# A change to a kernel

A Trainium2 kernel in raw Bass. Each change is traced through the code before it is run; then its result is given, and at the end why.

## The inputs

From the reference program:

~~~python
D_MODEL = 1024
BATCH = 1
SEQ = 512
DEPTH = 1
DEC_BATCH = 8
DEC_SEQ = 4
PAST_LEN = 1024
PAGE_SIZE = 128
HEAD_DIM = 64
N_Q_HEADS = 8
N_KV_HEADS = 2
Q_PER_KV = N_Q_HEADS // N_KV_HEADS
WINDOW = 128
ATTN_BLOCK = 128
ATTN_WIDTH = N_Q_HEADS * HEAD_DIM
KV_WIDTH = N_KV_HEADS * HEAD_DIM
CONV_WIDTH = D_MODEL // 4
CONV_K = 3
N_MEM = 256
N_MEM_HEADS = 4
MEM_WIDTH = N_MEM_HEADS * HEAD_DIM
MIX_WIDTH = ATTN_WIDTH + CONV_WIDTH + MEM_WIDTH
IN_WIDTH = ATTN_WIDTH + 2 * KV_WIDTH + 3 * CONV_WIDTH + MEM_WIDTH
N_EXPERTS = 32
TOP_K = 4
D_FF = D_MODEL
SWIGLU_LIMIT = 7.0
SWIGLU_ALPHA = 1.702
MOE_BLOCK = 128
EPS = 1e-5
ATTN_SCALE = HEAD_DIM ** -0.5
kernel_name = "hybrid_swa_shortconv_memxattn_moe_step"
_drawn_inputs = setup_inputs
def setup_inputs(seed: int = 0) -> dict:
    key = jax.random.key(seed)
    ks = jax.random.split(key, 24)
    f32 = jnp.float32
    win_len = min(WINDOW, PAST_LEN)
    def nrm(k, shape, scale):
        return jax.random.normal(k, shape, f32) * scale
    return {
        'x_prompt': nrm(ks[0], (BATCH, SEQ, D_MODEL), 1.0),
        'x_sample': nrm(ks[1], (DEC_BATCH, DEC_SEQ, D_MODEL), 1.0),
        'mem_prompt': nrm(ks[2], (BATCH, N_MEM, D_MODEL), 1.0),
        'cache_win_k': nrm(ks[3], (DEPTH, DEC_BATCH, win_len, N_KV_HEADS, HEAD_DIM), 1.0),
        'cache_win_v': nrm(ks[4], (DEPTH, DEC_BATCH, win_len, N_KV_HEADS, HEAD_DIM), 1.0),
        'state_conv': nrm(ks[5], (DEPTH, DEC_BATCH, CONV_K - 1, CONV_WIDTH), 1.0),
        'cache_mem_k': nrm(ks[6], (DEPTH, DEC_BATCH, N_MEM, N_MEM_HEADS, HEAD_DIM), 1.0),
        'cache_mem_v': nrm(ks[7], (DEPTH, DEC_BATCH, N_MEM, N_MEM_HEADS, HEAD_DIM), 1.0),
        'g_attn_norm': 1.0 + nrm(ks[8], (DEPTH, D_MODEL), 0.01),
        'w_in': nrm(ks[9], (DEPTH, D_MODEL, IN_WIDTH), D_MODEL ** -0.5),
        'conv_w': nrm(ks[10], (DEPTH, CONV_K, CONV_WIDTH), CONV_K ** -0.5),
        'attn_sinks': nrm(ks[11], (DEPTH, N_Q_HEADS), 0.5),
        'g_mem_norm': 1.0 + nrm(ks[12], (DEPTH, D_MODEL), 0.01),
        'w_mem_kv': nrm(ks[13], (DEPTH, D_MODEL, 2 * MEM_WIDTH), D_MODEL ** -0.5),
        'g_mix_out': 1.0 + nrm(ks[14], (DEPTH, MIX_WIDTH), 0.01),
        'w_out': nrm(ks[15], (DEPTH, MIX_WIDTH, D_MODEL), MIX_WIDTH ** -0.5),
        'g_ffn_norm': 1.0 + nrm(ks[16], (DEPTH, D_MODEL), 0.01),
        'w_router': nrm(ks[17], (DEPTH, D_MODEL, N_EXPERTS), D_MODEL ** -0.5),
        'b_router': nrm(ks[18], (DEPTH, N_EXPERTS), 0.01),
        'w_gate_up': nrm(ks[19], (DEPTH, N_EXPERTS, D_MODEL, 2 * D_FF), D_MODEL ** -0.5),
        'b_gate_up': nrm(ks[20], (DEPTH, N_EXPERTS, 2 * D_FF), 0.01),
        'w_down': nrm(ks[21], (DEPTH, N_EXPERTS, D_FF, D_MODEL), D_FF ** -0.5),
        'b_down': nrm(ks[22], (DEPTH, N_EXPERTS, D_MODEL), 0.01),
        'g_final': 1.0 + nrm(ks[23], (D_MODEL,), 0.01),
    }
def setup_inputs(seed=0):
    import zlib
    import numpy as np
    out = dict(_drawn_inputs(seed))
    spreads = {}
    factors = {'g_mem_norm': 2.885, 'b_gate_up': 8.0, 'b_down': 8.0, 'g_final': 5.795}
    for name, (base, spread) in spreads.items():
        noise = np.random.default_rng([zlib.crc32(name.encode()), seed]).standard_normal(out[name].shape)
        drawn = base * np.exp(spread * noise) if base else spread * noise
        out[name] = __import__('jax').numpy.asarray(drawn.astype(out[name].dtype))
    for name, factor in factors.items():
        out[name] = (out[name] * factor).astype(out[name].dtype)
    return out
~~~

## The kernel

This version passes the check below. Parts that the changes do not touch are left out, as marked.

~~~python
from contextlib import ExitStack
import numpy as np
import concourse.bass as bass
from concourse import mybir
F32 = mybir.dt.float32
F32R = mybir.dt.float32r
I32 = mybir.dt.int32
U32 = mybir.dt.uint32
ALU = mybir.AluOpType
ACT = mybir.ActivationFunctionType
AX = mybir.AxisListType
P = 128
# ... lines 13 to 21 left out
NE, TOPK = 32, 4
# ... lines 23 to 25 left out
ROWS = [P, P, P, P, NSM]
# ... lines 27 to 29 left out
EXTRA = 20
FROM_TABLE = 10
TOP_KEY = 32768
UB = 4
NCH = 6
CHW = 4096
HALVES = 2 * NCH
# ... lines 37 to 39 left out
assert NE % UB == 0 and EXTRA % UB == 0 and HALVES % HBUF == 0
BLOCKS = -(-NT // CAP)
assert EXTRA >= (NT * TOPK) // CAP
_C = {}
_n = 0
for _name, _w in (("ident", P), ("tri", P), ("ones", P), ("dist", 256), ("slot", CAP),
                  ("tokid", NTT), ("sel", 8), ("valid", NTT), ("iota", NE), ("blk", EXTRA),
# ... lines 47 to 50 left out
def constants():
# ... lines 52 to 77 left out
    put("blk", np.arange(EXTRA)[None, :])
# ... lines 79 to 82 left out
def build(nc, x_prompt, x_sample, mem_prompt, cache_win_k, cache_win_v, win_kT, mem_kT, cache_mem_v,
# ... lines 84 to 87 left out
    with ctx:
# ... lines 89 to 98 left out
        def sem(name):
            if name not in sems:
                sems[name] = ctx.enter_context(nc.semaphore(name))
            return sems[name]
# ... lines 103 to 128 left out
        eid_i = sb("eid_i", EXTRA + 1, I32)
# ... lines 130 to 196 left out
        NVC = NE + EXTRA + 2
# ... lines 198 to 207 left out
        nbig = max(NTT * TOPK, EXTRA) * NE
# ... lines 209 to 259 left out
        def counted(n):
            return n if isinstance(n, int) and n < FROM_TABLE else n - (NE - FROM_TABLE)
        def wait(eng, name, value):
            if not isinstance(value, int) or value > 0:
# ... lines 264 to 279 left out
        HALF_UNITS = [1 if kind in ("sswa", "smem") else 2 for kind, n, nh, w in UNITS]
# ... lines 281 to 324 left out
        def half_at(i, last):
            if i < HALVES:
                return (SEQ_LAST if last else SEQ)[i]
            return SEQ[i - HALVES][0] + 1, SEQ[i - HALVES][1]
        def place(n, i):
            return n * HALVES + (2 + i)
# ... lines 331 to 333 left out
        def _(sp):
# ... lines 335 to 407 left out
                    sp.wait_ge(sem("st_out"), 16 * N_OUT_STORES)
                    for q in range(3):
                        load_chunk(0, q)
                sp.wait_ge(sem("h_part"), 6 * (j + 1) if j < 4 else 26)
                if j + 2 < 4:
                    load_x(j + 2)
                sp.dma_start(y_tbl[j * P:j * P + ROWS[j], :], hrow[0:ROWS[j], j % 2, :]).then_inc(sem(f"st_h{j % 2}"), 16)
                sp.wait_ge(sem("hn_ready"), j + 1 if j < NTT - 1 else NTT + 1)
                sp.dma_start(hn_tbl[j * P:j * P + ROWS[j], :], hnr[0:ROWS[j], j % 2, :]).then_inc(sem(f"st_hn{j % 2}"), 16)
            sp.wait_ge(sem("lg_pe"), NTT)
            sp.wait_ge(sem("sq_pe"), NTT)
            for par, n in ((0, 3), (1, 2)):
                sp.wait_ge(sem(f"st_h{par}"), 16 * n)
                sp.wait_ge(sem(f"st_hn{par}"), 16 * n)
            sp.wait_ge(sem("gathered"), 16)
            sp.wait_ge(sem("group_pe"), 2)
            for q in range(3, 6):
                load_chunk(0, q)
            sp.wait_ge(sem("route_ready"), 1)
            flag = sp.value_load(flag_i[0:1, 0:1], min_val=0, max_val=1)
            def biases_in(m, expert, part):
                sp.wait_ge(sem("spare_bias_in"), m * 6 + (2 * part - 3))
                load_biases(expert, part)
            def refill(q, expert, used):
                sp.wait_ge(sem("w_used"), used)
                load_chunk(expert, q)
            def refills(n):
                for q in (1, 2):
                    refill(q, n + 1, n * HALVES + (2 * q + 2))
                biases_in(n + 1, n + 1, 2)
                for q in (3, 4):
                    refill(q, n + 1, n * HALVES + (2 * q + 2))
                biases_in(n + 2, n + 2, 0)
                refill(0, n + 2, n * HALVES + HALVES)
                biases_in(n + 2, n + 2, 1)
                refill(5, n + 1, n * HALVES + HALVES + 2)
# ... lines 444 to 446 left out
            for n in range(2 * UB):
                refills(n)
                if n == 2 * UB - 1:
                    sp.wait_ge(sem("table"), 16 * NTT * TOPK)
                    sp.dma_start(slot_sb[0:CAP], slot_tbl.rearrange("(s e) c -> s e c", e=NE)).then_inc(sem("ld_cst"), 16)
            with sp.Fori(2, NE // UB - 1) as it:
                for u in range(UB):
                    refills(it * UB + u)
# ... lines 455 to 457 left out
            for q in (1, 2):
                refill(q, n + 1, n * HALVES + (2 * q + 2))
            biases_in(n + 1, n + 1, 2)
            for q in (3, 4):
                refill(q, n + 1, n * HALVES + (2 * q + 2))
            refill(5, n + 1, n * HALVES + HALVES + 2)
# ... lines 464 to 473 left out
            sp.wait_ge(sem("w_used"), (NE - 1) * HALVES + 4)
# ... lines 475 to 478 left out
            with sp.If(flag > 0):
# ... lines 480 to 484 left out
                refill(0, e, n * HALVES + HALVES)
                refill(1, e, (NE - 1) * HALVES + 4)
                refill(2, e, (NE - 1) * HALVES + 6)
                with sp.Fori(0, EXTRA // UB) as it:
                    for u in range(UB):
                        n = it * UB + (NE + u)
                        e = sp.value_load(eid_i[0:1, bass.ds(it * UB + u, 1)], min_val=0, max_val=NE - 1)
                        refill(3, e, n * HALVES - 4)
                        refill(4, e, n * HALVES - 2)
                        f = sp.value_load(eid_i[0:1, bass.ds(it * UB + (u + 1), 1)], min_val=0, max_val=NE - 1)
                        refill(0, f, n * HALVES + 2)
                        biases_in(n + 1, f, 0)
                        refill(5, e, n * HALVES + 2)
                        refill(1, f, n * HALVES + 4)
                        refill(2, f, n * HALVES + 6)
                        biases_in(n + 1, f, 2)
                        biases_in(n + 1, f, 1)
                sp.wait_ge(sem("w_used"), (NE + EXTRA) * HALVES + 2)
                sp.wait_ge(sem("w_low"), (NE + EXTRA) * HALVES + 4)
                for q in range(2):
                    sp.wait_ge(sem(f"chunk{q}"), 16 * (NE + EXTRA + 1))
                sp.dma_start(gfin, g_final.rearrange("(a n) -> a n", a=1).broadcast_to([P, D])).then_inc(sem("ld_gf"), 16)
                sp.wait_ge(sem("scattered"), (NE + EXTRA - 1) * 16)
# ... lines 508 to 511 left out
        def _(pool):
# ... lines 513 to 537 left out
            def bias_rows(n, part):
                pool.wait_ge(sem(("ld_vec_bias0", "ld_mem0_bias1", "ld_mem1_bias2")[part]), n * 16 + 32)
                if not isinstance(n, int):
# ... lines 541 to 552 left out
            for j in range(1, NTT):
# ... lines 554 to 564 left out
                elif j == 2:
# ... lines 566 to 571 left out
            def slots(n, k):
                wait(pool, "info_pe", counted(n) - 1)
                nc.gpsimd.tensor_copy(rv[:, k % 2], rv_all[:, bass.ds(n, 1)].rearrange("p o j c -> p (o j) c")).then_inc(sem("rv_ready"), 1)
                pool.wait_ge(sem("rv_ready"), n)
            for par, n in ((0, 3), (1, 2)):
                pool.wait_ge(sem(f"st_hn{par}"), 16 * n)
            bound = pool.alloc_register("bound")
            pool.wait_ge(sem("eid_zero"), 1)
            none = pool.value_load(eid_i[0:1, EXTRA:EXTRA + 1], min_val=0, max_val=0)
            def table_rows(first, last):
                pool.wait_ge(sem("ld_gffn"), 32)
                pool.wait_ge(sem("slot_rows"), 1)
                pool.reg_add(bound, none, CAP * NE - 1)
                for i in range(first, last):
                    n = ROWS[i // TOPK]
                    nc.gpsimd.indirect_dma_start(
                        slot_tbl[:, :], bass.IndirectOffsetOnAxis(ap=slot_i[0:n, i:i + 1].bitcast(U32), axis=0),
                        slot_row[0:n, i, :], None, bounds_check=bound, oob_is_err=False).then_inc(sem("table"), 16)
            def table_slots(n, k):
                pool.wait_ge(sem("ld_cst"), 32)
                nc.gpsimd.tensor_copy(idx_i[0:CAP, k % UB:k % UB + 1], slot_sb[0:CAP, bass.ds(n, 1), 0])
                nc.gpsimd.tensor_copy(gcol[0:CAP, k % UB:k % UB + 1], slot_sb[0:CAP, bass.ds(n, 1), 1]).then_inc(sem("rv_ready"), 1)
                pool.wait_ge(sem("rv_ready"), n)
            def gather(n, k, table=False):
                if not table:
                    pool.wait_ge(sem("idx_ready"), counted(n) + 1)
                pool.reg_add(bound, none, NT - 1)
                nc.gpsimd.indirect_dma_start(
                    xg[0:CAP, k % 2, :], None, hn_tbl[:, :],
                    bass.IndirectOffsetOnAxis(ap=idx_i[0:CAP, k % UB:k % UB + 1].bitcast(U32), axis=0),
                    bounds_check=bound, oob_is_err=False).then_inc(sem("gathered"), 16)
            def scatter(n, k):
                pool.wait_ge(sem("yrow_ready"), n * 2)
                wait(pool, "scattered", n * 16 - 16)
                pool.reg_add(bound, none, NT - 1)
                nc.gpsimd.indirect_dma_start(
                    y_tbl[:, :], bass.IndirectOffsetOnAxis(ap=idx_i[0:CAP, (k - 1) % UB:(k - 1) % UB + 1].bitcast(U32), axis=0),
                    yrow[0:CAP, (k - 1) % 2, :], None,
                    bounds_check=bound, oob_is_err=False, compute_op=ALU.add).then_inc(sem("scattered"), 16)
            def head(m):
                if m:
                    slots(m, 0)
                    gather(m, 0)
                    for part in range(3):
                        bias_rows(m, part)
                slots(m + 1, 1)
                wait(pool, "w_used", (m - 1) * HALVES + 9)
                gather(m + 1, 1)
                if not m:
                    bias_rows(1, 0)
            def period(n, k, last=False, table=False, bare=False, overflow=False):
                old = not (last or table or bare)
                if old:
                    slots(n + 2, k)
                if not isinstance(n, int) or n > 0:
                    scatter(n, k)
                if not last:
# ... lines 629 to 635 stand in the diff
                    gather(n + 2, k + 2, table)
                if not last:
                    bias_rows(n + 1, 2)
                if old and not overflow or table:
                    bias_rows(n + 2, 0)
                if old and isinstance(n, int) and 2 <= n < 7:
                    table_rows(4 * (n - 2), 4 * (n - 1))
            gather(0, 0)
            pool.wait_ge(sem("gates_ready"), 3)
            head(0)
            pool.wait_ge(sem("route_ready"), 1)
            flag = pool.value_load(flag_i[0:1, 0:1], min_val=0, max_val=1)
            for par, n in ((0, 3), (1, 2)):
                pool.wait_ge(sem(f"st_h{par}"), 16 * n)
            for u in range(2 * UB):
                period(u, u)
            with pool.Fori(2, NE // UB - 1) as it:
                for u in range(UB):
                    period(it * UB + u, u, table=True)
            last_slots = bass.IndirectOffsetOnAxis(ap=idx_i[0:CAP, UB - 1:UB].bitcast(U32), axis=0)
            def rows_last(blocks, times):
                pool.wait_ge(sem("ld_gf"), 16 * times)
                pool.wait_ge(sem("scattered"), (blocks - 1) * 16)
                pool.reg_add(bound, none, NT - 1)
                nc.gpsimd.indirect_dma_start(yl[0:CAP, :], None, y_tbl[:, :], last_slots,
                                             bounds_check=bound, oob_is_err=False).then_inc(sem("ld_yl"), 16)
# ... lines 662 to 665 left out
            def last_store(times):
                pool.reg_add(bound, none, NT - 1)
# ... lines 668 to 671 left out
                nc.gpsimd.indirect_dma_start(y_out[:, :], last_slots, yl[0:CAP, :], None,
                                             bounds_check=bound, oob_is_err=False).then_inc(sem("st_last"), 16)
            for u in range(UB):
                period(NE - UB + u, u, u == UB - 1, u < 2, u == 2)
# ... lines 676 to 678 left out
            with pool.Else():
                head(NE)
                with pool.Fori(0, EXTRA // UB) as it:
                    for u in range(UB):
                        period(it * UB + (NE + u), u, overflow=True)
                rows_last(NE + EXTRA, 2)
                last_store(2)
        @block.scalar
        def _(ac):
# ... lines 688 to 736 left out
            def softmax_exp(i, part=0):
                kind, n, nh, w = UNITS[i]
                s, par, m = s_view(i), 8 * (i % 2), nh // HALF_UNITS[i]
                if part == 0:
# ... lines 741 to 743 left out
                    if kind in ("swa", "sswa"):
                        nc.scalar.activation(esum[:, par:par + nh], sarg[:, par:par + nh], ACT.Exp)
                for h in range(part * m, part * m + m):
                    src = s_psum(i)[:, h, :] if kind in ("mem", "smem") else s[:, h, :]
                    last = nc.scalar.activation(s[:, h, :], src, ACT.Exp, bias=negm[:, par + h:par + h + 1], scale=SCALE,
                                                accum_out=rsum[:, par + h:par + h + 1])
# ... lines 750 to 753 left out
            def probs_out(i, ks):
                kind, n, nh, w = UNITS[i]
                for k in ks:
# ... lines 757 to 760 left out
                    elif kind in ("mem", "smem"):
# ... lines 762 to 770 left out
            def attn_out(i):
# ... lines 772 to 775 left out
                elif kind == "mem":
                    nc.scalar.copy(zT[:, 6:8, n * P:(n + 1) * P], split(bank[:, 0:256], 2)).then_inc(sem("job_out"), 1)
                elif kind == "sswa":
# ... lines 779 to 904 left out
            def high_part(n, i, last=False):
                d, t = half_at(i, last)
                ac.wait_ge(sem(f"chunk{t // 2}"), n * 16 + 16 * (d + 1))
                wait(ac, "w_used", place(n, i) - (HBUF - 1))
                nc.scalar.copy(high_w(i), raw_w(t)).then_inc(sem("w_high"), 1)
            def y_rows(n, k, used):
                ac.wait_ge(sem("w_used"), used)
# ... lines 912 to 916 left out
            def gate_over(n, fh):
                ac.wait_ge(sem("w_used"), n * HALVES + 4 * fh + 4)
# ... lines 919 to 930 left out
            def bias_seed(n, q):
                ac.wait_ge(sem("bias_cast"), n * 6 + (q + 1))
                if q < 4 and (not isinstance(n, int) or n > 0):
# ... lines 934 to 966 left out
            def period(n, k, last=False):
                for i in range(10 if last else HALVES):
                    if i == 0 and (not isinstance(n, int) or n > 0):
                        y_rows(n, k, n * HALVES + 2)
                    if i == 2:
                        gate_over(n, 0)
                        gate_sigmoid(n, 0)
                    if i == 6:
                        gate_over(n, 1)
                        if not last:
                            x_high(n + 1)
                        gate_sigmoid(n, 1)
                    if not last or i + 3 < 10:
                        high_part(n, i + 3, last)
                    if i == 3:
                        bias_seed(n, 4)
                        bias_seed(n, 5)
                    if last and i == 5:
                        row_squares(2, 1)
                    if last and i == 6:
                        row_squares(3, 1)
                        row_squares(4, 1)
                    if last and i == 7:
                        act_high(n, 1)
                        row_squares(0, 1)
                        row_squares(1, 1)
                    if i == 4:
                        act_high(n, 0)
                    if i == 6 and not last:
                        bias_seed(n + 1, 0)
                    if i == 8 and not last:
                        act_high(n, 1)
                    if i >= 9 and not last:
                        bias_seed(n + 1, i - 8)
            ac.wait_ge(sem("lg_pe"), NTT)
            ac.wait_ge(sem("sq_pe"), NTT)
            for par, n in ((0, 3), (1, 2)):
                ac.wait_ge(sem(f"st_h{par}"), 16 * n)
                ac.wait_ge(sem(f"st_hn{par}"), 16 * n)
# ... lines 1006 to 1010 left out
            for u in range(2 * UB):
                period(u, u)
            with ac.Fori(2, NE // UB - 1) as it:
                for u in range(UB):
                    period(it * UB + u, u)
            for u in range(UB):
                period(NE - UB + u, u, u == UB - 1)
# ... lines 1018 to 1022 left out
            with ac.Else():
                ac.wait_ge(sem("w_used"), NE * HALVES)
                head(NE)
                with ac.Fori(0, EXTRA // UB) as it:
                    for u in range(UB):
                        period(it * UB + (NE + u), u)
# ... lines 1029 to 1037 left out
        def _(dv):
# ... lines 1039 to 1104 left out
            def scores(i):
                kind, n, nh, w = UNITS[i]
                s, par = s_view(i), 8 * (i % 2)
# ... lines 1108 to 1116 left out
                elif kind == "sswa":
# ... lines 1118 to 1120 left out
                if kind in ("swa", "sswa"):
                    sk = slice(0, 8) if kind == "swa" else slice(8, 10)
                    link(v.tensor_tensor(mx[:, 0:nh], mx[:, 0:nh], sink8[:, sk], ALU.max))
                    link(v.tensor_scalar(negm[:, par:par + nh], mx[:, 0:nh], -SCALE, None, ALU.mult))
                    v.tensor_tensor(sarg[:, par:par + nh], negm[:, par:par + nh], sink[:, sk], ALU.add).then_inc(sem("negm_ready"), 1)
                else:
                    v.tensor_scalar(negm[:, par:par + nh], mx[:, 0:nh], -SCALE, None, ALU.mult).then_inc(sem("negm_ready"), 1)
# ... lines 1128 to 1177 left out
            def square_sums(j):
                n, par = ROWS[j], j % 2
                dv.wait_ge(sem("sq_ready"), j + 1)
                wait(dv, "sq_pe", j - 1)
                v.tensor_reduce(sqs[:, par, 0, 0:n], sq[:, 0:4, 0:n].rearrange("p t n -> p n t"), AX.X, ALU.add)
                v.tensor_reduce(sqs[:, par, 1:3, 0:n], sq[:, 4:8, 0:n].rearrange("p (c t) n -> p c n t", c=2), AX.X, ALU.add).then_inc(sem("sq_sums"), 1)
# ... lines 1184 to 1194 left out
            def h_parts(j, xs):
                n, par = ROWS[j], j % 2
                if xs[0] == 0:
                    dv.wait_ge(sem("rs3_ready"), j + 1)
                    dv.wait_ge(sem(f"ld_xr{par}"), 16 * (j // 2 + 1))
                    wait(dv, f"st_h{par}", 16 * (j // 2))
                for x in xs:
# ... lines 1202 to 1205 left out
                    v.scalar_tensor_tensor(
                        out=hrow[0:n, par, cols], in0=ring_bank("part", j, x)[0:n, :], scalar=rs3[0:n, j * 3 + part:j * 3 + part + 1],
                        in1=xr[0:n, par, cols] if x % 3 == 0 else hrow[0:n, par, cols], op0=ALU.mult, op1=ALU.add).then_inc(sem("h_part"), 1)
# ... lines 1209 to 1218 left out
            def h_norm(j):
                n, par = ROWS[j], j % 2
# ... lines 1221 to 1223 left out
                v.scalar_tensor_tensor(out=hnr[0:n, par, :], in0=hrow[0:n, par, :], scalar=rsh[0:n, j:j + 1], in1=gffn[0:n],
                                       op0=ALU.mult, op1=ALU.mult).then_inc(sem("hn_ready"), 1)
            def h_norm_half(j, half):
                n, par, cols = ROWS[j], j % 2, slice(half * 512, (half + 1) * 512)
                dv.wait_ge(sem("rsh_ready"), j + 1)
                v.scalar_tensor_tensor(out=hnr[0:n, par, cols], in0=hrow[0:n, par, cols], scalar=rsh[0:n, j:j + 1], in1=gffn[0:n, cols],
# ... lines 1230 to 1279 left out
            v.memset(eid_i[:, EXTRA:EXTRA + 1], 0).then_inc(sem("eid_zero"), 1)
# ... lines 1281 to 1372 left out
            def hot_slots(n, k):
                wait(dv, "info_pe", counted(n) - 1)
                v.tensor_tensor(hot[:, k % 2], c_("slot").rearrange("p (o s) -> p o s", o=1).broadcast_to([P, NTT, CAP]),
                                posm[:, :, bass.ds(n, 1)].broadcast_to([P, NTT, CAP]), ALU.is_equal).then_inc(sem("hot_ready"), 1)
            def slot_info(n, k, again=True):
                dv.wait_ge(sem("info_pe"), counted(n) + 1)
                wait(dv, "scattered", n * 16 - 48)
                info = banks[6][0:CAP, 416:420]
                if again:
                    v.tensor_scalar(idx_i[0:CAP, k % UB:k % UB + 1], info[:, 0:1], float(NT), None, ALU.add).then_inc(sem("idx_ready"), 1)
                v.tensor_reduce(gcol[0:CAP, k % UB:k % UB + 1], info[:, 2:4], AX.X, ALU.add).then_inc(sem("gcol_ready"), 1)
# ... lines 1384 to 1412 left out
            with dv.If(flag > 0):
                for par, n in ((0, 3), (1, 2)):
                    dv.wait_ge(sem(f"st_hn{par}"), 16 * n)
# ... lines 1416 to 1428 left out
                sel, tmp, shf = (b[:, 0:EXTRA * NE].rearrange("p (i e) -> p i e", e=NE) for b in (big1, big2, big3))
                for i in range(EXTRA):
# ... lines 1431 to 1436 left out
                one = wk[:, 7, 0:EXTRA]
                link(v.tensor_reduce(one, sel, AX.X, ALU.add))
                link(v.tensor_scalar(one, one, -1.0, None, ALU.add))
                for j in range(NTT):
                    pj, gj = posm[:, j, NE:NE + EXTRA], gate[:, j, NE:NE + EXTRA]
                    pe_ = posm[:, j:j + 1, 0:NE].broadcast_to([P, EXTRA, NE])
# ... lines 1443 to 1446 left out
                    link(v.tensor_tensor(tmp, gate[:, j:j + 1, 0:NE].broadcast_to([P, EXTRA, NE]), sel, ALU.mult))
                    link(v.tensor_reduce(gj, tmp, AX.X, ALU.add))
                for i in range(EXTRA):
                    link(v.tensor_tensor(tmp[:, i, :], sel[:, i, :], c_("iota"), ALU.mult))
                link(v.tensor_reduce(one, tmp, AX.X, ALU.add))
                link(v.tensor_copy(eid_i[:, 0:EXTRA], one))
                link(gate_parts(P, 0, NTT, NE, NE + EXTRA))
                skipped = chain[0] - c0
            with dv.Else():
                v.memset(eid_i[:, 0:EXTRA], 0).then_inc(sem("dve_chain"), skipped)
# ... lines 1457 to 1467 left out
            def clip_up(n, fh):
                dv.wait_ge(sem("w_used"), n * HALVES + 4 * fh + 4)
                wait(dv, "act_pe", n * 2 + (fh - 1))
                v.tensor_scalar(up[0:CAP, fh, :], banks[2 * fh + 1][0:CAP, :], LIMIT, -LIMIT, ALU.min, ALU.max).then_inc(sem("up_ready"), 1)
            def swiglu(n, fh):
                m = n * 2 + fh
                u, g = up[0:CAP, fh, :], sg[0:CAP, fh, :]
                dv.wait_ge(sem("sig_ready"), m + 1)
                v.scalar_tensor_tensor(out=g, in0=banks[2 * fh][0:CAP, :], scalar=LIMIT, in1=g, op0=ALU.min, op1=ALU.mult).then_inc(sem("glu_made"), 1)
                dv.wait_ge(sem("glu_made"), m + 1)
                dv.wait_ge(sem("up_ready"), m + 1)
                v.scalar_tensor_tensor(out=u, in0=u, scalar=1.0, in1=g, op0=ALU.add, op1=ALU.mult).then_inc(sem("glu_ready"), 1)
            def head(m):
                if m:
                    for i in (10, 11):
                        low_part(m - 1, i, True)
                if not m:
                    slot_info(0, 0, again=False)
                    low_part(m - 1, 10, True)
                else:
                    hot_slots(m, 0)
                    slot_info(m, 0)
                hot_slots(m + 1, 1)
                x_low(m)
                if not m:
                    low_part(m - 1, 11, True)
                low_part(m - 1, 12, True)
                low_part(m - 1, 13, True)
                slot_info(m + 1, 1)
            def row_means(j, times):
                n = ROWS[j]
                dv.wait_ge(sem("ssf_raw"), 7 * (times - 1) + ROW_ORDER.index(j) + 1)
                v.tensor_scalar(ssf[0:n, j:j + 1], ssf[0:n, j:j + 1], 1.0 / D, EPS, ALU.mult, ALU.add).then_inc(sem("ssf_ready"), 1)
            def row_scale(j, times):
                n = ROWS[j]
                dv.wait_ge(sem("rsf_ready"), NTT * (times - 1) + ROW_ORDER.index(j) + 1)
                v.scalar_tensor_tensor(out=yf[0:n, j, :], in0=yf[0:n, j, :], scalar=rsf[0:n, j:j + 1], in1=gfin[0:n],
                                       op0=ALU.mult, op1=ALU.mult).then_inc(sem("yf_ready"), 1)
            def row_weights(j, times):
                dv.wait_ge(sem("ld_gf"), 16 * times)
                dv.wait_ge(sem(f"ld_y{j}"), 16 * times)
                v.tensor_tensor(yg[j], yf[:, j, :], gfin, ALU.mult).then_inc(sem("yf_ready"), 1)
            def rows_final(times):
# ... lines 1511 to 1515 left out
            def last_rows(times):
                dv.wait_ge(sem("ld_yl"), 16 * times)
                dv.wait_ge(sem("w_used"), NE * HALVES + (times - 1) * (EXTRA * HALVES + 2))
                if times == 1:
                    dv.wait_ge(sem("rv_ready"), NE - 1)
                for half in range(2):
                    cols = slice(half * 512, (half + 1) * 512)
                    v.scalar_tensor_tensor(out=yl[0:CAP, cols], in0=banks[4 + half][0:CAP, :], scalar=gcol[0:CAP, UB - 1:UB], in1=yl[0:CAP, cols],
                                           op0=ALU.mult, op1=ALU.add).then_inc(sem("yl_sum"), 1)
                dv.wait_ge(sem("ssl_raw"), 2)
                v.scalar_tensor_tensor(out=ssl[0:CAP, 0:1], in0=ssl[0:CAP, 0:1], scalar=EPS, in1=ssl[0:CAP, 1:2],
                                       op0=ALU.add, op1=ALU.add).then_inc(sem("ssl_ready"), 1)
                dv.wait_ge(sem("rsl_ready"), 1)
                v.scalar_tensor_tensor(out=yl[0:CAP, :], in0=yl[0:CAP, :], scalar=rsl[0:CAP, 0:1], in1=gfin[0:CAP],
                                       op0=ALU.mult, op1=ALU.mult).then_inc(sem("yl_ready"), 1)
            def period(n, k, last=False, table=False, bare=False):
                old = not (last or table or bare)
                for i in range(10 if last else HALVES):
                    if i == 2:
                        clip_up(n, 0)
                    if i == 6:
                        clip_up(n, 1)
                        if not last:
                            x_low(n + 1)
                    if i == (7 if last else 9):
                        act_low(n, 1)
                    if last and i == 7:
                        row_means(3, 1)
                        row_means(4, 1)
                    if i == 10 and old:
                        slot_info(n + 2, k + 2)
                    if not last or i + 2 < 10:
                        low_part(n, i + 2, last)
                    if i == 0 and old:
                        hot_slots(n + 2, k)
                    if isinstance(n, int) and n == 0 and i == 4:
                        table_keys()
                    if isinstance(n, int) and n == 0 and i == 8:
                        table_tops()
                    if isinstance(n, int) and n == 1 and i in (1, 4, 7, 10):
                        table_gates(i // 3)
                    if i == 2:
                        swiglu(n, 0)
                    if i == 4:
                        act_low(n, 0)
                    if i == 6:
                        swiglu(n, 1)
                    if last and i == 6:
                        row_means(2, 1)
                        row_weights(0, 1)
                        row_weights(1, 1)
            head(0)
            for u in range(2 * UB):
                period(u, u)
            with dv.Fori(2, NE // UB - 1) as it:
                for u in range(UB):
                    period(it * UB + u, u, table=True)
            for u in range(UB):
                period(NE - UB + u, u, u == UB - 1, u < 2, u == 2)
            rows_final(1)
            with dv.If(flag == 0):
                last_rows(1)
            with dv.Else():
                dv.wait_ge(sem("w_used"), NE * HALVES)
                head(NE)
                with dv.Fori(0, EXTRA // UB) as it:
                    for u in range(UB):
                        period(it * UB + (NE + u), u)
                dv.wait_ge(sem("gathered"), (NE + EXTRA + 2) * 16)
                row_means(2, 2)
                row_weights(0, 2)
                row_weights(1, 2)
                row_means(3, 2)
                row_means(4, 2)
                rows_final(2)
                last_rows(2)
        @block.tensor
        def _(pe):
            mm, tr = nc.tensor.matmul, nc.tensor.transpose
            def spare(count, bank, tile):
                for _ in range(count):
                    mm(bank[:, 0:P], tile, tile, start=True, stop=True)
            pe.wait_ge(sem("spare_bias_in"), 1)
            spare(8, banks[7], kvr[:, 0, 0:P])
# ... lines 1600 to 1651 left out
            def scores(i):
# ... lines 1653 to 1664 left out
                elif kind == "mem":
# ... lines 1666 to 1668 left out
                    elif n == 1:
# ... lines 1670 to 1676 left out
                elif kind == "sswa":
# ... lines 1678 to 1699 left out
            def probs_T(i, ks):
# ... lines 1701 to 1706 left out
                for k in ks:
# ... lines 1708 to 1715 left out
                    elif kind == "mem":
                        for x in range(4):
                            last = tr(bank[:, x * P:(x + 1) * P], s[:, k * 2 + x // 2, (x % 2) * P:(x % 2 + 1) * P], ident)
                    elif kind == "sswa":
# ... lines 1720 to 1727 left out
            def values(i):
# ... lines 1729 to 1738 left out
                elif kind == "mem":
# ... lines 1740 to 1744 left out
                elif kind == "sswa":
# ... lines 1746 to 1823 left out
            def router_rows(j):
                n, par = ROWS[j], j % 2
                pe.wait_ge(sem("h_part"), 6 * (j + 1) if j < NTT - 1 else 6 * j + 2)
                for half in range(2):
                    bank = ring("hT", j, half)
                    for k in range(4):
                        kk = half * 4 + k
                        last = tr(bank[:, k * P:k * P + n], hrow[0:n, par, kk * P:(kk + 1) * P], ident[0:n, 0:n])
                    last.then_inc(sem("hT_pe"), 1)
            def router(j):
                n, par = ROWS[j], j % 2
                pe.wait_ge(sem("hT_ready"), 3 * j + 2)
                bank = ring("hT", j, 2)
                for t in range(2):
                    for g in range(4):
                        last = mm(bank[g * NE:(g + 1) * NE, 0:n], wr[:, 4 * t + g, :], hnT[:, par, 4 * t + g, 0:n], start=(t == 0), stop=(t == 1))
# ... lines 1840 to 1968 left out
            router(NTT - 1)
            places(NTT - 2)
            router_sums(NTT - 1)
            spare(4, banks[1], ident)
            places(NTT - 1)
            spare(3, banks[1], ident)
            def info(n, k):
                pe.wait_ge(sem("hot_ready"), counted(n) + 1)
                pe.wait_ge(sem("rv_ready"), n)
                wait(pe, "gcol_ready", counted(n))
                for j in range(NTT):
                    last = mm(banks[6][0:CAP, 416:420], hot[:, k % 2, j, :], rv[:, k % 2, j, :], start=(j == 0), stop=(j == NTT - 1))
                last.then_inc(sem("info_pe"), 1)
            def x_rows(n, k):
                pe.wait_ge(sem("gathered"), n * 16 + 16)
                if isinstance(n, int) and n in (0, NE):
                    pe.wait_ge(sem("gcol_ready"), counted(n) + 1)
                if not isinstance(n, int) or n > 0:
                    pe.wait_ge(sem("act_low"), n * 2 - (0 if isinstance(n, int) and n == NE else 1))
                for half in range(2):
                    for q in range(4):
                        kk = half * 4 + q
                        last = tr(x_bank(half)[:, q * CAP:(q + 1) * CAP], xg[0:CAP, k % 2, kk * P:(kk + 1) * P], ident[0:CAP, 0:CAP])
                    last.then_inc(sem("xg_pe"), 1)
            def act_rows(n, fh, overflow=False):
                pe.wait_ge(sem("glu_ready"), n * 2 + (fh + 1))
                if fh == 0 and overflow:
                    pe.wait_ge(sem("gcol_ready"), counted(n + 2))
                elif fh == 0:
                    pe.wait_ge(sem("gcol_ready"), min(n + 2, FROM_TABLE) if isinstance(n, int) else FROM_TABLE)
                for q in range(4):
                    last = tr(banks[6 + fh][:, q * CAP:(q + 1) * CAP], up[0:CAP, fh, q * P:(q + 1) * P], ident[0:CAP, 0:CAP])
                last.then_inc(sem("act_pe"), 1)
            def products(bank, high, low, wh, wl, stop):
                mm(bank, high, wh, start=False, stop=False, skip_group_check=True)
                mm(bank, low, wh, start=False, stop=False, skip_group_check=True)
                return mm(bank, high, wl, start=False, stop=stop, skip_group_check=True)
            def gate_up(n, i, last, k):
                d, t = half_at(i, last)
                q = t // 2
                bank = banks[q][0:CAP, :]
                if t % 2 == 0:
                    pe.wait_ge(sem("spare_bias_in"), (n + d) * 6 + (q + 2))
                pe.wait_ge(sem("w_low"), place(n, i) + 1)
                wh, wl = split(high_w(i), 4), split(low_w(t), 4)
# ... lines 2014 to 2016 left out
                ins.then_inc(sem("w_used"), 1)
            def down(n, i, last, middle=None):
# ... lines 2019 to 2021 left out
                    pe.wait_ge(sem("act_low"), n * 2 + (f0 // 4 + 1))
                pe.wait_ge(sem("w_low"), place(n, i) + 1)
                wh, wl = split(high_w(i), 2), split(low_w(t), 2)
                for c in range(2):
                    for dh in range(2):
                        cols = slice(dh * 512, (dh + 1) * 512)
                        ins = products(banks[4 + dh][0:CAP, :], aH[:, f0 + c, :], aL[:, f0 + c, :], wh[:, c, cols], wl[:, c, cols],
                                       f0 + c == KD - 1)
                    if c == 0 and middle:
                        act_rows(n, 1)
                ins.then_inc(sem("w_used"), 1)
            def head(m):
                if m:
                    info(m, 0)
                x_rows(m, 0)
                pe.wait_ge(sem("x_low"), m * 2 + 2)
                gate_up(m - 1, 10, True, 0)
                gate_up(m - 1, 11, True, 0)
                info(m + 1, 1)
            def period(n, k, last=False, table=False, bare=False, overflow=False):
                gate_up(n, 0, last, k)
                gate_up(n, 1, last, k)
                gate_up(n, 2, last, k)
                gate_up(n, 3, last, k)
                gate_up(n, 4, last, k)
                act_rows(n, 0, overflow)
                gate_up(n, 5, last, k)
                if not last:
                    x_rows(n + 1, k + 1)
                pe.wait_ge(sem("spare_bias_in"), n * 6 + 7)
                down(n, 6, last)
                down(n, 7, last, middle=last)
                if not last:
                    pe.wait_ge(sem("x_low"), n * 2 + 4)
                    gate_up(n, 8, last, k + 1)
                    act_rows(n, 1)
                    gate_up(n, 9, last, k + 1)
                    if not (table or bare):
                        info(n + 2, k)
                down(n, 8 if last else 10, last)
                down(n, 9 if last else 11, last)
            pe.wait_ge(sem("hot_ready"), 1)
            for j in range(NTT):
                last = mm(banks[6][0:CAP, 416:418], hot[:, 0, j, :], rv_all[:, 0, j, 0:2], start=(j == 0), stop=(j == NTT - 1))
            last.then_inc(sem("pos_pe"), 1)
            spare(5, banks[1], ident)
            pe.wait_ge(sem("gates_ready"), 3)
            pe.wait_ge(sem("idx_ready"), 1)
            for j in range(NTT):
                last = mm(banks[6][0:CAP, 416:420], hot[:, 0, j, :], rv_all[:, 0, j, :], start=(j == 0), stop=(j == NTT - 1))
            last.then_inc(sem("info_pe"), 1)
            spare(8, banks[1], ident)
            pe.wait_ge(sem("route_ready"), 1)
            flag = pe.value_load(flag_i[0:1, 0:1], min_val=0, max_val=1)
# ... lines 2076 to 2079 left out
            for u in range(2 * UB):
                period(u, u)
            with pe.Fori(2, NE // UB - 1) as it:
                for u in range(UB):
                    period(it * UB + u, u, table=True)
            for u in range(UB):
                period(NE - UB + u, u, u == UB - 1, u < 2, u == 2)
            with pe.If(flag > 0):
                head(NE)
                with pe.Fori(0, EXTRA // UB) as it:
                    for u in range(UB):
                        period(it * UB + (NE + u), u, overflow=True)
# ... lines 2092 to 2133 left out
~~~

## The check

Each version is built for the chip and then run in the instruction-level simulator with its race detector on. The run must end, and the outputs must be finite and agree with the reference within bounds. A version can fail by a data race, a semaphore race, a deadlock, NaN or inf, wrong values, a read of memory that it has not written, or a refusal by the build. The simulator fills memory that was never written with NaN and refuses most reads of bytes that still belong to an earlier tile.

## Change 1, to the kernel above

~~~diff
--- before.py
+++ after.py
@@ -629,7 +629,6 @@
                     if overflow:
                         bias_rows(n + 1, 0)
                     bias_rows(n + 1, 1)
-                    pool.wait_ge(sem("w_used"), n * HALVES + 9)
                 if table:
                     table_slots(n + 2, k + 2)
                 if old or table:
~~~

### Trace

1. One hunk, in the Pool engine's `period`, under `if not last`. It deletes `pool.wait_ge(sem("w_used"), n * HALVES + 9)`, which stood after `bias_rows(n + 1, 1)` and before `table_slots(n + 2, k + 2)` and `gather(n + 2, k + 2, table)`. Nearby state: `idx_i` and `gcol` (4 slots), `xg` (2 slots), semaphores `rv_ready` and `gathered`. No shape, operand or increment changes.

2. What the wait meant. PE's `head(0)` makes two `w_used` increments and each full period makes twelve, so period n starts at 12n+2. `gate_up` 0..5 brings it to 12n+8; then `x_rows(n + 1, k + 1)` runs; `down(n, 6)` gives 12n+9. The wait therefore put Pool after `x_rows(n+1)`, which itself waits `gathered` >= (n+1)*16+16.

3. Is `xg` overwritten early? `gather(n+2)` writes slot n%2, last read by `x_rows(n)` in PE period n-1. For n >= 1, `scatter(n, k)` first waits `yrow_ready` >= 2n. Those rows come after ACT's `y_rows(n, k, n * HALVES + 2)` waits `w_used` >= 12n+2, past `x_rows(n)`. At n=8 that is 98. For n=0 there is no scatter, but `gather(2)` waits `idx_ready` >= 3, from `slot_info(2)`, from `info(2)` in PE period 0, after `x_rows(0)`. The bytes stay protected.

4. Are `idx_i` and `gcol` overwritten early? `table_slots(10, 2)` writes slot 2, last held by block 6. Its scatter is `scatter(7)`; `scatter(8)` waits `scattered` >= 112, so that DMA has finished. Its `gcol` use precedes `yrow_ready` 14, while `scatter(8)` waits 16. The same distances hold at n=20 and n=29. `gather(n+1)` may still be reading slot (n+1)%4, but the new write goes to (n+2)%4.

5. Does `gathered` keep one meaning per wait? First the old path, n=0..7: `gather(n+2)` waits `idx_ready` >= n+3. DVE gives it in `slot_info(n+2)` after `info_pe` n+3, and PE issues `info(n+2)` after `x_rows(n+1)`. So `gather(n+1)` is complete and its wait met before `gather(n+2)` starts. In overflow, `counted(n) = n - 22` keeps the same chain. Here the removed line was redundant.

6. Table path, n=8..29: `if not table` skips `idx_ready`. At n=8, `gather(9)` was issued in Pool period 7, and PE waits for it in period 8 with `gathered` >= 160. Before `gather(10)` Pool meets `yrow_ready` 16 (`w_used` 98), `scattered` 112, `bias_rows(9, 1)`, and `table_slots(10)` with `ld_cst` 32 and its own `rv_ready` 10. `x_rows(9)` lies beyond `w_used` 104.

7. Does the bias load supply the order? `bias_rows(9, 1)` waits `ld_mem0_bias1` >= 176. SP issues block 9's part 1 in `refills(7)`, after `refill(0, 9, 96)` and `spare_bias_in` >= 53. ACT makes that seed at the end of its period 7. Nothing there requires `x_rows(9)`. The rest of `bias_rows` is partly left out; the printed lines show no later wait.

8. At period 7's end, `bias_rows(8, 2)` comes after `gather(9)`. It waits for block 8's load, issued by `refills(7)` after `w_used` 90, again before `x_rows(9)`. In period 8's own tail `bias_rows(10, 0)` comes after `gather(10)`, too late to help it. A middle trip, n=20: `gather(22)` can start with `w_used` near 242, while `x_rows(21)`, at 248, waits `gathered` 352. Last, n=29: `gather(31)` against `x_rows(30)`, waiting 496. Neither has an intervening completion wait.

9. Can the increments mix? Both gathers are Pool DMAs on one semaphore. The Trainium skill, on DMA, says DMAs through one engine or queue are not ordered in completion, and that with two in flight on one semaphore the later one's early +1s can fill the earlier one's count. With `gather(9)` part landed, increments of `gather(10)` can lift `gathered` to 160 and release `x_rows(9)`.

10. Progress: removing a wait adds no cycle, and counts are unchanged. Unit n=30 is `bare` and gathers nothing.

11. Buffer reuse closes, and the old path closes through `idx_ready`. The table path leaves a `gathered` wait that two different DMAs can satisfy, first at n=8 and on every table period after. A stale `xg` read is a possible consequence, but the unordered semaphore is structural. The forecast is a semaphore race; the remaining doubt is the unprinted part of `bias_rows`.

Verdict before the run: it fails with a semaphore race (chance of passing: 10 in 100).

### Result

The version failed with a semaphore race.

~~~text
SemaphoreRace: Pool (I-1686) increments semaphore 142:gathered from 160 to 176 and is not ordered after PE (I-13318)'s wait for it >= 160, which can be met by Pool (I-1625) (incremented it to 160) and also by this update: on hardware the wait may pass after either.
~~~

## Trying a fix

Step 9 found it: PE's wait for `gathered` >= 160 is `x_rows(9)`; I-1625 is `gather(9)`, I-1686 `gather(10)`, the first table gather. A repair can order each table gather after the previous one's completion; waiting inside `gather` covers every table period without restoring `w_used`.

~~~diff
--- before.py
+++ after.py
@@ -596,4 +596,6 @@
                 if not table:
                     pool.wait_ge(sem("idx_ready"), counted(n) + 1)
+                else:
+                    pool.wait_ge(sem("gathered"), n * 16)
                 pool.reg_add(bound, none, NT - 1)
                 nc.gpsimd.indirect_dma_start(
~~~

Before `gather(10)` Pool now waits for 160, so its increments follow every increment that `x_rows(9)` counts; the same holds through `gather(31)`. The awaited gather is already issued, so no cycle arises. Steps 3 and 4 keep `xg`, `idx_i` and `gcol` safe. The remaining risk is a left-out line of `bias_rows` that relied on the deleted wait; the printed load chain makes that unlikely. Chance of passing: 87 in 100.

The patched version passed the check.

The pass confirms that Pool's own wait orders each table gather after the previous one; the patched version was not run on a chip. This cures the fault and keeps the deleted `w_used` wait out. It gives up having two table gathers in flight together and holds Pool's later `bias_rows` until the earlier one lands. The old and overflow paths keep the order of `idx_ready`, so no other printed `gather` call needs mending.

## Why change 1 failed

The message rests on a rule of which it names only the first half of the cure: an increment that a wait does not count, but that can also meet it, must be ordered after that wait or after the increments that it counts. Before the change the first held: the 105th `w_used` increment comes from `down(8, 6)`, after `x_rows(9)`. The patch supplies the second.

A chip can be harmed too: the Trainium skill on DMA describes a second DMA's early engine completions filling the first one's count, so PE could transpose stale `xg` rows (not run).

The trace in hindsight. The forecast was right. Steps 6 to 9 decided it: they named the two gathers and the wait that the message reports, though not the 176 that `gather(10)` raises `gathered` to. Step 7 rested on left-out lines: the rest of `bias_rows` and the place where `bias_seed` increments `spare_bias_in`. The link from `y_rows` to `yrow_ready` in step 3 is also unprinted. The failing run settles the doubt in step 11: nothing hidden in `bias_rows` orders the pair. The patched version passed without the deleted wait, which agrees with steps 3 and 4 on buffer reuse.

To carry over. When a wait between DMAs that share a semaphore is removed, check for each path whether another wait puts the next increment after the consumer's wait on the previous one, or after the increments which that wait counts; safe buffer reuse alone does not show it.
